# A change to a kernel

A Trainium2 kernel in raw Bass. Each change is traced through the code before it is run; then its result is given, and at the end why.

## The inputs

From the reference program:

~~~python
D_MODEL = 1024
BATCH = 1
SEQ = 256
DEPTH = 1
D_RNN = 1024
RNN_BLOCKS = 8
RNN_BW = D_RNN // RNN_BLOCKS
CONV_W = 4
LRU_C = 8.0
N_HEADS = 8
HEAD_DIM = 128
D_ATTN = N_HEADS * HEAD_DIM
MOBA_BLOCK = 256
MOBA_TOPK = 3
Q_CHUNK = 32
N_BRANCH = 2
D_FF = 2816
FFN_CONV_W = 3
D_IN = 2 * D_RNN + 3 * D_ATTN + N_BRANCH * D_MODEL
EPS = 1e-6
NEG = -1e30
ROPE_THETA = 10000.0
BLOCK = 128
HEAD_DIM_2 = 64
SWA_HEADS = 8
SWA_KV_HEADS = 2
SWA_GROUP = SWA_HEADS // SWA_KV_HEADS
WINDOW = 128
MLA_HEADS = 8
MLA_NOPE_DIM = 64
MLA_ROPE_DIM = 32
MLA_V_DIM = 64
MLA_QK_DIM = MLA_NOPE_DIM + MLA_ROPE_DIM
Q_LORA_RANK = 384
KV_LORA_RANK = 256
D_FF_2 = -(-8 * D_MODEL // (3 * 256)) * 256
IN_SIZES = [
    SWA_HEADS * HEAD_DIM_2,
    SWA_KV_HEADS * HEAD_DIM_2,
    SWA_KV_HEADS * HEAD_DIM_2,
    Q_LORA_RANK,
    KV_LORA_RANK,
    MLA_ROPE_DIM,
    D_MODEL,
    D_MODEL,
]
IN_WIDTH = int(sum(IN_SIZES))
IN_OFFSETS = [int(v) for v in np.cumsum(IN_SIZES)[:-1]]
def setup_inputs(seed=0):
    out = dict(first_inputs(seed))
    for name, value in second_inputs(seed + 1).items():
        if name != "x":
            out[name + "_2"] = value
    return out
def setup_inputs(seed=0):
    import zlib
    import numpy as np
    out = dict(_drawn_inputs(seed))
    spreads = {}
    factors = {'norm1_g': 6.286,
     'conv_b': 3.466,
     'b_r': 8.0,
     'b_i': 8.0,
     'q_norm_g': 8.0,
     'k_norm_g': 8.0,
     'norm2_g': 3.353,
     'ffn_conv_b': 8.0,
     'mix_norm_g_2': 8.0,
     'swa_sinks_2': 165.083,
     'q_norm_g_2': 8.0,
     'kv_norm_g_2': 8.0,
     'ffn_norm_g_2': 13.455,
     'final_norm_g_2': 23.969}
    for name, (base, spread) in spreads.items():
        noise = np.random.default_rng([zlib.crc32(name.encode()), seed]).standard_normal(out[name].shape)
        drawn = base * np.exp(spread * noise) if base else spread * noise
        out[name] = __import__('jax').numpy.asarray(drawn.astype(out[name].dtype))
    for name, factor in factors.items():
        out[name] = (out[name] * factor).astype(out[name].dtype)
    return out
~~~

## The kernel

This version passes the check below. Parts that the changes do not touch are left out, as marked.

~~~python
import numpy as np
import concourse.bass as bass
from concourse import mybir
from contextlib import ExitStack
P = 128
SEQ = 256
HALVES = SEQ // P
D = 1024
KD = D // P
FF = 2816
FT = FF // P
HEADS = 8
SLAB = 2048
# ... lines 14 to 55 left out
S2_SEQ, S2_GA, S2_UQ, S2_UKV, S2_GB = FFN1 + 33, FFN1 + 39, FFN1 + 43, FFN1 + 45, FFN1 + 46
S2_OSWA, S2_OMLA, S2_OUT = FFN1 + 50, FFN1 + 52, FFN1 + 54
# ... lines 58 to 68 left out
def half_strip(s):
    if S_GATE <= s < S_OUT:
        return (s - S_GATE) % 2
    if S2_GA <= s < S2_UQ or S2_GB <= s < S2_OSWA:
# ... lines 73 to 78 left out
def gate_strip(s):
# ... lines 80 to 83 left out
    if S2_GB <= s < S2_OSWA:
        return 2 + (s - S2_GB) // 2
    return None
def slab_columns(s):
    if PLAN[s][1] == "strip":
        return 4 * strip_width(s)
    return {"nope": 3 * HEADS * NOPE, "rope": 3 * HEADS * ROPE}.get(PLAN[s][1], SLAB)
def group_plan():
    groups = []
    for s, (_, kind, _) in enumerate(PLAN):
# ... lines 94 to 96 left out
        elif kind == "blocks":
            groups += [(s, i, "act") for i in range(8)]
        elif half_strip(s) is not None:
            groups += [(s, i, (None, "dve" if gate_strip(s) is None else "act")[half_strip(s)]) for i in range(HALVES)]
        elif S_Q <= s < S_GATE or S2_SEQ <= s < S2_GA:
            groups.append((s, 0, "act"))
        elif S2_UQ <= s < S2_UKV:
            groups += [(s, i, "dve" if (s, i) == (S2_UQ, 1) else "act") for i in range(2)]
        elif s == S2_UKV:
            groups += [(s, i, ("dve", "act")[i % 2]) for i in range(4)]
        elif S2_OSWA <= s < S2_OUT:
# ... lines 108 to 111 left out
GROUPS = group_plan()
GROUP_OF = {(s, i): g for g, (s, i, _) in enumerate(GROUPS)}
def bank_plan():
    banks, last, before = [], {}, []
    for g, (s, i, _) in enumerate(GROUPS):
        if half_strip(s) is not None:
# ... lines 118 to 121 left out
        if strip_of(s) is not None:
            b = None
        elif s < S_RI:
            b = s % 4
        elif s == S_RI:
            b = i % 4
        elif s in (S2_OSWA + 1, S2_OMLA + 1):
            b = 2 + i
        elif out_slab(s) is not None:
            b = ((3, 1) if s < FFN1 else (1, 3))[out_slab(s) % 2]
        elif s in (S2_UQ + 1, S2_UKV):
            b = (3, 2)[i] if s < S2_UKV else (0, 1, 3, 2)[i]
        else:
            b = g % 2
        before.append(last.get(b))
        banks.append(b)
        last[b] = g
    return banks, before
BANK, BEFORE = bank_plan()
def emptied(g):
    who = GROUPS[g][2]
    return who, sum(1 for x in GROUPS[:g + 1] if x[2] == who)
LAG_S, LAG_E, LAG_N, LAG_PT, LAG_PV = 1, 2, 3, 4, 5
def steps_at(s):
    return [s - S_GATE] if S_GATE <= s < S_PR + LAG_PV else []
PAIR_TURN = {1: 0, 2: 1, 3: 2}
PAIR_TURN_LATE = {4: 3}
ROPE_K_TURN, ROPE_Q_TURN = 3, 8
# ... lines 150 to 156 stand in the diff
    return S_GATE < s < S_PA or S2_GA < s < S2_OUT
def late_cut(s):
    return S2_UQ <= s <= S2_UKV
def unit_of(step):
    return step if 0 <= step < HEADS else None
def pair(p):
    return HEADS + p + 1
def program(nc, t):
    f32, f32r = mybir.dt.float32, mybir.dt.float32r
    ALU, ACT, AX = mybir.AluOpType, mybir.ActivationFunctionType, mybir.AxisListType.X
    with ExitStack() as ctx:
        def sb(name, shape, dt=f32):
            return ctx.enter_context(nc.sbuf_tensor(name, shape, dt))
        def sem(name):
# ... lines 171 to 178 left out
        pairs = [(ACT0[:, :, 0:SEQ], ACT0[:, :, SEQ:2 * SEQ]),
# ... lines 180 to 183 left out
        VV = sb("vv", [P, SLAB])
# ... lines 185 to 190 left out
        pT = sb("pT", [P, 2, 3 * P])
# ... lines 192 to 202 left out
        sinks = sb("sinks", [P, 2, HEADS])
        rowt = sb("rowt", [1, HEADS])
# ... lines 205 to 209 left out
        ssqk = sb("ssqk", [P, 2, HALVES, HEADS])
        rqk = sb("rqk", [P, 2, HALVES, HEADS])
        cq = sb("cq", [P, 2, HALVES, HEADS])
# ... lines 213 to 220 left out
        junk = pT[:, 0, :]
# ... lines 222 to 225 left out
        SQ = VV[:, :].rearrange("p (k n) -> p k n", k=KD)
        xrp = QK[:, 0:4 * (SEQ + KW - 1)].rearrange("p (b m n) -> p b m n", b=2, m=2)
        decay = VV[:, :].rearrange("p (k n) -> p k n", k=KD)
# ... lines 229 to 232 left out
        v_s = VV[:, :].rearrange("p (h d) -> p h d", h=HALVES)
# ... lines 234 to 240 left out
        vb = QK[:, HALVES * SEQ_COLS:HALVES * SEQ_COLS + HALVES * HEADS * VD].rearrange(
            "p (h d) -> p h d", h=HALVES)
        q_r = VV[:, 0:1024].rearrange("p (h d) -> p h d", h=HALVES)
        k_r = VV[:, 1024:1280].rearrange("p (h d) -> p h d", h=HALVES)
        q_m = XA[:, :].rearrange("p (n t) -> p n t", n=HEADS)
        k_m = GG[:, :].rearrange("p (n t) -> p n t", n=HEADS)
# ... lines 247 to 251 left out
        act_parts = [tuple(a[:, 2 * i:2 * i + 2, :] for a in pairs[1]) for i in range(2)]
        fing = XA[:, 0:D]
        outp = GG[:, :].rearrange("p (h d) -> p h d", h=HALVES)
        pp = [ctx.enter_context(nc.psum_tensor(f"pp{i}", [P, 2, 512], f32)) for i in range(4)]
        ps = [pp[i // 2][:, i % 2, :] for i in range(8)]
        UP, GATE = pp[3], pp[0]
        def strip_banks(strip):
            return (ps[6], ps[7]) if strip % 2 == 0 else (ps[4], ps[5])
        PST, PSS, PSPT, PSPV, PSA, PSB = ps[2], (ps[3], ps[7]), (ps[4], ps[6]), ps[5], ps[6], ps[7]
        PSM = (ps[6], ps[7], ps[4], ps[5])
        def out_pair(s):
            return pp[((1, 0) if s < FFN1 else (0, 1))[out_slab(s) % 2]]
        def gate_half(c, h):
            k = 4 * h + 2 * (c % 2)
            return (T0 if c < 2 else T1)[:, k:k + 2, :]
        def bank_halves(g):
            return ps[BANK[g]][:, :].rearrange("p (m n) -> p m n", m=2)
        def merged_bank(i):
            return PSM[i % 4][:, :].rearrange("p (m n) -> p m n", m=2)
        def merged_tiles(i):
            return slice(2 * (i % 4), 2 * (i % 4) + 2)
# ... lines 273 to 279 stand in the diff
        def sums_bank(n):
            return PSA if n == 0 else ps[3]
        first_in = [sem(f"first_in{i}") for i in range(len(FIRST_PIECES) + 2)]
        in_misc, in_fing, out_done = sem("in_misc"), sem("in_fing"), sem("out_done")
        raw_in = [sem(f"raw_in{i}") for i in range(RING)]
        hi_ready, lo_ready, down_used = sem("hi_ready"), sem("lo_ready"), sem("down_used")
        group_done = sem("group_done")
        bank_free = {"act": sem("bank_free_act"), "dve": sem("bank_free_dve")}
        act_step, dve_step, pool_step = sem("act_step"), sem("dve_step"), sem("pool_step")
        dve_loop = [sem("dve_loop0"), sem("dve_loop1")]
        sp_exp, consts, tap0 = sem("sp_exp"), sem("consts"), sem("conv_tap0")
        pool_small, first_used, dve_hi = sem("pool_small"), sem("first_used"), sem("dve_hi")
        sp_in, sp_ready = sem("sp_in"), sem("sp_ready")
        x_ready, first_hi, first_lo, row_T = sem("x_ready"), sem("first_hi"), sem("first_lo"), sem("rstd_row_T")
        h_hi, h_lo, sq_ready, ssum, rms_root, rstd_ready, rms_root2, rstd2_ready = (sem(n) for n in (
# ... lines 295 to 302 left out
        aT, aTe, aS, aM, aE, aN, aPT, aPTe, aPV, aH, aL = (sem(n) for n in (
# ... lines 304 to 307 left out
        rope_q, rope_ka, cq_ss, cq_r, cq_s, cq_T, cq_hi, cq_lo = (sem(n) for n in (
            "rope_q", "rope_ka", "cq_ss", "cq_r", "cq_scaled", "cq_T", "cq_hi", "cq_lo"))
# ... lines 310 to 319 left out
        U2_FREE = [emptied(GROUP_OF[(s, 0)])[1] for s in range(S2_SEQ, S2_GA)]
        ROOTS = {0: 1, 1: 2, 3: 3}
        CQ_ROUND = ((0, 1), (2, 3), (4,))
        def used_value(s):
# ... lines 324 to 326 left out
            if base <= s < base + 3 * STEPS:
                i = s - base
                n0 = 0 if base == FFN1 else STEPS
                if i < 2:
                    return group_done, GROUP_OF[(base, 0)] + i + 1
# ... lines 332 to 336 left out
                return group_done, GROUP_OF[(base, 0)] + 2 * (j + 1) + kind + 1
            return group_done, max(g for (x, _), g in GROUP_OF.items() if x == s) + 1
        def x_value(n, c):
# ... lines 340 to 343 left out
            return bank_free["dve"], emptied(GROUP_OF[((S_OUT if n == 1 else S2_OUT) + c // 2, 0)])[1]
# ... lines 345 to 397 left out
        def _(e):
# ... lines 399 to 403 left out
            def hi(slot, raw_v, used):
# ... lines 405 to 407 left out
                e.activation(whi[slot][:, :], raw[slot][:, :], ACT.Copy).then_inc(hi_ready, 1)
# ... lines 409 to 411 left out
            def free_bank(ins):
                ins.then_inc(bank_free["act"], 1)
            def norm_hi(n, gains, h_dst, chunks):
                for c in chunks:
                    e.wait_ge(*x_value(n, c))
                    e.activation(h_dst[:, c, :], X[:, c, :], ACT.Copy, scale=gains[:, c:c + 1]).then_inc(h_hi, 1)
# ... lines 418 to 425 left out
            def att(step):
                u = unit_of(step)
                if u is not None:
# ... lines 429 to 432 left out
                    e.activation(qT[:, b, :], PST[:, 0:SEQ], ACT.Copy)
                    e.activation(kT[:, b, :], PST[:, SEQ:2 * SEQ], ACT.Copy, scale=qkg[:, :]).then_inc(aTe, 1)
                u = unit_of(step - LAG_PT)
                if u is not None:
                    e.wait_ge(aPT, u + 1)
                    if u >= 2:
                        e.wait_ge(aPV, u - 1)
                    e.activation(pT[:, u % 2, :], PSPT[u % 2][:, 0:3 * P], ACT.Copy).then_inc(aPTe, 1)
                u = unit_of(step - LAG_PV)
                if u is not None:
                    e.wait_ge(aPV, u + 1)
                    e.activation(pairs[2][0][:, u, :], PSPV[:, 0:SEQ], ACT.Copy).then_inc(aH, 1)
                u = unit_of(step - LAG_E)
                if u is not None:
# ... lines 447 to 454 left out
            def pair_turned(p):
                e.wait_ge(aT, pair(p))
                e.wait_ge(aS, pair(p) - 1)
                if p == 0:
                    ins = e.activation(qkT[:, 0, :, :], PST[:, :].rearrange("p (i n) -> p i n", i=2), ACT.Copy)
                else:
                    ins = e.activation(qkT[:, 0, 0, :], PST[:, 0:SEQ], ACT.Copy)
                ins.then_inc(aTe, 1)
            def rope_key_out():
                e.wait_ge(rope_kT, 1)
                e.activation(k_m[NOPE:MLA_D, 0, :], PSKR, ACT.Copy).then_inc(rope_k0, 1)
                e.wait_ge(rope_k0, 1)
                e.dma_start(k_m[NOPE:MLA_D, 1:HEADS, :],
                            k_m[NOPE:MLA_D, 0:1, :].to_broadcast([ROPE, HEADS - 1, SEQ])).then_inc(rope_k_all, 16)
            def rope_query_out(r):
                e.wait_ge(rope_qT, 1)
                e.activation(q_m[NOPE:MLA_D, r:r + 5:4, :],
                             PSQR[ROPE * r:ROPE * r + ROPE, :].rearrange("p (j n) -> p j n", j=2),
# ... lines 473 to 483 stand in the diff
                for i in range(2):
                    for h, cols in ((0, slice(0, P)), (1, slice(P, 3 * P))):
                        ins = e.activation(x[:, i, cols], x[:, i, cols], ACT.Exp, bias=nb2[:, i, h:h + 1],
                                           scale=(64 if p < 4 else MLA_D) ** -0.5,
                                           accum_out=sums2[:, i, h:h + 1])
                if p < 4:
                    ins = e.activation(esink2[:, :, :], zs2[:, :, :], ACT.Exp)
                ins.then_inc(aE, 1)
            e.wait_ge(consts, 1)
            e.activation(finr[:, 0:1], epst[:, :], ACT.Sqrt)
            def hi_part(dst, src, done):
                e.activation(dst, src, ACT.Copy).then_inc(hi_ready if done else first_hi, 1)
            e.wait_ge(first_in[0], 16)
            for k in range(KD):
                norm_hi(0, pcol[:, G1:G1 + KD], pairs[0][0], (k,))
# ... lines 499 to 512 left out
            def xa_parts(s):
                e.wait_ge(xa_ready, s + 1)
                e.activation(pairs[1][0][:, 2 * s:2 * s + 2, :], xa[:, 2 * s:2 * s + 2, :], ACT.Copy).then_inc(xa_hi, 1)
            for s in range(S_XR, S_G):
                e.wait_ge(bank_free["dve"], s + 1)
# ... lines 518 to 530 left out
            for s in range(S_G, S_RI):
# ... lines 532 to 534 left out
                e.wait_ge(bank_free["dve"], s + 1)
                e.activation(gg[:, 2 * i:2 * i + 2, :], gg[:, 2 * i:2 * i + 2, :], ACT.Gelu_apprx_tanh).then_inc(g_ready, 1)
            for i in range(8):
                g = GROUP_OF[(S_RI, i)]
                e.wait_ge(group_done, g + 1)
                for m in range(2):
                    blk = 2 * (i % 4) + m
                    dst = (T0 if i < 4 else T1)[:, blk, :]
                    ins = e.activation(dst, ps[BANK[g]][:, SEQ * m:SEQ * m + SEQ], ACT.Tanh, scale=0.5,
# ... lines 544 to 547 left out
            e.wait_ge(bank_free["act"], 8)
# ... lines 549 to 555 left out
            def evac_strip(s, dst, col):
                g = GROUP_OF[(s, 0)]
                width = strip_width(s)
                e.wait_ge(group_done, g + 1)
                for h, bank in enumerate(strip_banks(strip_of(s))):
                    free_bank(e.activation(dst[:, h, col:col + width], bank[:, 0:width], ACT.Copy,
                                           scale=rstd_sq[:, h:h + 1]))
                e.wait_ge(bank_free["act"], emptied(g)[1])
# ... lines 564 to 595 left out
            e.wait_ge(bank_free["act"], emptied(GROUP_OF[(S_GATE - 1, 0)])[1])
            def gate(s, h):
                g = GROUP_OF[(s, h)]
# ... lines 599 to 602 left out
            def turned_hi(i):
                e.wait_ge(m_T, i + 1)
                e.activation(pairs[0][0][:, merged_tiles(i), :], merged_bank(i), ACT.Copy).then_inc(m_hi, 1)
            for s in range(S_GATE, FFN1):
# ... lines 607 to 616 left out
                if s >= S_OUT:
                    i = s - S_OUT
                    norm_hi(1, pcol[:, G2:G2 + KD], pairs[2][0], (2 * i, 2 * i + 1))
# ... lines 620 to 625 left out
            def ffn(which, base, n0, func):
                g_up = GROUP_OF[(base, 0)]
                free0 = emptied(g_up)[1]
                def cross(j, i, dst, banks):
                    e.wait_ge(group_done, j * 2 + (g_up + i + 1))
                    e.activation(dst, banks[:, :, SEQ:2 * SEQ], ACT.Copy).then_inc(f_cross, 1)
                def post(j, pre_a, pre_b, pre_c, last=False):
# ... lines 633 to 648 left out
                    e.activation(act_parts[last][0], actf, ACT.Copy).then_inc(f_hi, 1)
# ... lines 650 to 662 left out
            def rows(c, h):
                e.wait_ge(down_bank, 2 * c + h + 1)
                e.activation(outp[:, h, 512 * c:512 * c + 512], ps[2 + 2 * h + c][:, :], ACT.Copy).then_inc(rows_out, 1)
            rows(0, 0)
            rows(0, 1)
            norm_hi(2, pcol[:, MIXG:MIXG + KD], pairs[0][0], (0, 1))
            rows(1, 0)
            rows(1, 1)
            norm_hi(2, pcol[:, MIXG:MIXG + KD], pairs[0][0], (2, 3))
# ... lines 672 to 674 left out
            norm_hi(2, pcol[:, MIXG:MIXG + KD], pairs[0][0], range(4, KD))
# ... lines 676 to 684 left out
            e.wait_ge(bank_free["act"], U2_FREE[5])
# ... lines 686 to 692 left out
            def cq_parts(r):
                e.wait_ge(cq_T, r + 1)
                for c in CQ_ROUND[r]:
                    e.activation(pairs[1][0][:, c, :], PSCQ[r][:, SEQ * (c % 2):SEQ * (c % 2) + SEQ],
                                 ACT.Copy, scale=pcol[:, QLG + c:QLG + c + 1]).then_inc(cq_hi, 1)
            def uq_evac(s, i):
                g = GROUP_OF[(s, i)]
                e.wait_ge(group_done, g + 1)
                if s > S2_UQ:
                    free_bank(e.activation(qrr[:, i, :], ps[BANK[g]][:, 0:HEADS * ROPE], ACT.Copy))
                elif i == 0:
                    for dst, src in nope_parts(q_m, ps[BANK[g]], i):
                        ins = e.activation(dst, src, ACT.Copy)
                    free_bank(ins)
            def kv_evac(i):
                g = GROUP_OF[(S2_UKV, i)]
                e.wait_ge(group_done, g + 1)
                if i < 2:
                    for dst, src in nope_parts(k_m, ps[BANK[g]], i):
                        ins = e.activation(dst, src, ACT.Copy)
                else:
                    ins = e.activation(vb[:, i - 2, :], ps[BANK[g]][:, :], ACT.Copy)
                free_bank(ins)
            for s in range(S2_GA, FFN2):
                turn, late_turn, scores, probs, values = pairs_at(s)
                if turn is not None:
                    pair_turned(turn)
                if s - S2_GA == ROPE_K_TURN + 1:
                    rope_key_out()
# ... lines 722 to 729 stand in the diff
                    pair_exp(PAIR_S[S2_UQ + 1 - S2_GA])
                    kv_evac(1)
                    pre(s + 2)
                if S2_UQ <= s < S2_UKV:
                    uq_evac(s, 0)
                if late_turn is not None:
                    pair_turned(late_turn)
                if s == S2_UQ:
                    pre(s + 2)
                if probs is not None:
                    pair_probs(probs)
                if s == S2_GA + 1:
                    cq_parts(0)
                    cq_parts(1)
                if s == S2_GA + 2:
                    cq_parts(2)
                if S2_UQ <= s < S2_UKV:
                    uq_evac(s, 1)
                if s == S2_UKV:
                    kv_evac(3)
                gated = gate_strip(s) is not None and half_strip(s)
                if gated:
                    gate(s, 0)
                if scores is not None and s != S2_UQ + 1:
# ... lines 754 to 762 left out
                if s >= S2_OUT:
                    i = s - S2_OUT
                    norm_hi(3, pcol[:, FFNG:FFNG + KD], pairs[2][0], (2 * i, 2 * i + 1))
# ... lines 766 to 769 left out
            def square_sum(h, c):
                e.wait_ge(down_bank, 4 + 2 * h + c + 1)
                e.activation(VV[:, 0:512], ps[2 + 2 * h + c][:, :], ACT.Square,
# ... lines 773 to 785 left out
            e.activation(outp[:, 1, 0:512], outp[:, 1, 0:512], ACT.Copy, scale=finr[:, 1:2]).then_inc(y_scaled, 1)
# ... lines 787 to 789 left out
        def _(e):
# ... lines 791 to 827 left out
            def normed(g, dst):
                e.wait_ge(group_done, g + 1)
                e.tensor_tensor(dst, ps[BANK[g]][:, :].rearrange("p (m n) -> p m n", m=2), bc2(rstd_bc[:, :], 2),
                                ALU.mult).then_inc(bank_free["dve"], 1)
            def att(step):
                u, un, ul = (unit_of(step - lag) for lag in (LAG_S, LAG_N, LAG_PV))
                if un is not None:
# ... lines 835 to 839 left out
                if u is not None:
# ... lines 841 to 847 left out
                if ul is not None:
                    e.wait_ge(aH, ul + 1)
                    e.tensor_tensor(pairs[2][1][:, ul, :], PSPV[:, 0:SEQ], pairs[2][0][:, ul, :].bitcast(f32),
                                    ALU.subtract).then_inc(aL, 1)
            def pair_norm(p):
                e.wait_ge(aE, pair(p))
# ... lines 854 to 861 left out
            def pair_max(p):
                e.wait_ge(aS, pair(p))
                e.wait_ge(aPT, pair(p) - 2)
                x = soft[p % 2][:, 0:2, :]
                mask = masks[:, 1 if p < 4 else 0, :].unsqueeze(1).to_broadcast([P, 2, 3 * P])
                link(e.tensor_tensor(x, PSS2[:, :, 0:3 * P], mask, ALU.add))
                e.reduce_max(mx2[:, :, 0], x[:, :, 0:P], AX)
                link(e.reduce_max(mx2[:, :, 1], x[:, :, P:3 * P], AX))
                if p < 4:
                    sink, minus = (sinks[:, i, :].rearrange("p (i c) -> p i c", i=2)[:, :, p:p + 1].to_broadcast(
                        [P, 2, 2]) for i in range(2))
                    link(e.scalar_tensor_tensor(nb2[:, :, :], mx2[:, :, :], -(64 ** -0.5), minus, ALU.mult, ALU.min))
                    e.tensor_tensor(zs2[:, :, :], nb2[:, :, :], sink, ALU.add).then_inc(aM, 1)
                else:
# ... lines 876 to 882 stand in the diff
                e.memset(xrp[:, b, :, 0:KW - 1], 0.0)
            e.memset(ones[:, :], 1.0).then_inc(consts, 1)
            e.wait_ge(first_in[0], 16)
            def lo_part(slot, cols, src, i, done):
                if i:
                    e.wait_ge(*((hi_ready, slot + 1) if done else (first_hi, i)))
                e.tensor_tensor(wlo[slot][:, cols], src, whi[slot][:, cols].bitcast(f32),
                                ALU.subtract).then_inc(lo_ready if done else first_lo, 1)
            e.tensor_copy(whi[0][:, 0:512], chunks[:, 0, SEQ:]).then_inc(dve_hi, 1)
            e.wait_ge(dve_hi, 1)
            for k in range(KD):
                norm_lo(0, pcol[:, G1:G1 + KD], pairs[0][1], pairs[0][0], (k,))
                lo_part(k // 4, slice(512 * (k % 4), 512 * (k % 4) + 512), chunks[:, k, SEQ:], k - k // 4, k % 4 == 3)
            for i in range(2):
# ... lines 897 to 919 left out
            for s in range(S_XR, S_G):
                if s >= 2:
                    e.wait_ge(xa_ready, s - 1)
                normed(GROUP_OF[(s, 0)], xrp[:, s % 2, :, KW - 1:])
# ... lines 924 to 927 left out
            for s in range(S_G, S_RI):
                i = s - S_G
                normed(GROUP_OF[(s, 0)], gg[:, 2 * i:2 * i + 2, :])
# ... lines 931 to 952 left out
            e.wait_ge(bank_free["act"], emptied(GROUP_OF[(S_RI, 7)])[1])
# ... lines 954 to 969 left out
            for s in range(S_Q, S_GATE):
# ... lines 971 to 982 left out
                if s == S_V + 1:
                    e.wait_ge(sink_T, 1)
                    link(e.tensor_copy(sinks[:, 0, :], PST[:, 8:8 + HEADS]))
# ... lines 986 to 990 left out
                    for h in range(HALVES):
                        kk = k_s[:, h, :].rearrange("p (n d) -> p n d", n=HEADS)
                        ins = e.tensor_tensor(kk, kk, ssqk[:, 1, h, :].unsqueeze(2).to_broadcast([P, HEADS, P]),
# ... lines 994 to 997 left out
            def branch(s, h, quarters=False):
                g = GROUP_OF[(s, h)]
                if s < S_OUT:
                    strip, last_gate = (s - S_PR) // 2, S_PR - 1
                else:
                    strip = s - S2_OSWA
                    last_gate = (S2_UQ if strip < 2 else S2_OSWA) - 1
                dst = gate_half(strip, h)
                e.wait_ge(bank_free["act"], emptied(GROUP_OF[(last_gate, 1)])[1])
                e.wait_ge(group_done, g + 1)
                if not quarters:
                    e.scalar_tensor_tensor(dst, dst, 1.0, bank_halves(g), ALU.add,
                                           ALU.mult).then_inc(bank_free["dve"], 1)
                    e.wait_ge(bank_free["dve"], emptied(g)[1])
                    return
                for q in range(2):
                    last = e.scalar_tensor_tensor(dst[:, q, :], dst[:, q, :], 1.0, bank_halves(g)[:, q, :], ALU.add,
                                                  ALU.mult)
                    if q:
                        last.then_inc(bank_free["dve"], 1)
                        e.wait_ge(bank_free["dve"], emptied(g)[1])
# ... lines 1019 to 1021 left out
            def merge(c, h, q=None):
                a, b = (x if q is None else x[:, q, :] for x in (gate_half(c, h), gate_half(2 + c, h)))
                e.tensor_tensor(a, a, b, ALU.add).then_inc(merged, 1)
            def turned_lo(i):
                e.wait_ge(m_hi, i + 1)
                e.tensor_tensor(pairs[0][1][:, merged_tiles(i), :], merged_bank(i),
                                pairs[0][0][:, merged_tiles(i), :].bitcast(f32), ALU.subtract).then_inc(m_lo, 1)
            def residual(s, i):
                g = GROUP_OF[(s, 0)]
# ... lines 1031 to 1033 left out
                e.scalar_tensor_tensor(x, out_pair(s)[:, :, SEQ:2 * SEQ], 0.5, x, ALU.mult, ALU.add).then_inc(
                    bank_free["dve"], 1)
            for s in range(S_GATE, FFN1):
# ... lines 1037 to 1055 left out
                if S_OUT <= s < FFN1:
# ... lines 1057 to 1059 left out
                    norm_lo(1, pcol[:, G2:G2 + KD], pairs[2][1], pairs[2][0], (2 * i, 2 * i + 1))
# ... lines 1061 to 1067 left out
            def ffn(which, base, n0, n):
                g_up = GROUP_OF[(base, 0)]
                free0 = emptied(g_up)[1]
# ... lines 1071 to 1082 left out
                def post(j, pre_a, pre_b, pre_c, last=False):
                    state[0] = 0
                    dst = upn[:, :, FKW - 1:] if which == 1 else cv
                    both_parts(dst, UP, j, 0).then_inc(bank_free["dve"], 1)
                    e.wait_ge(bank_free["dve"], j * 2 + free0)
# ... lines 1088 to 1105 left out
                    both_parts(gt, GATE, j, 1).then_inc(bank_free["dve"], 1)
                    e.wait_ge(bank_free["dve"], j * 2 + (free0 + 1))
# ... lines 1108 to 1134 left out
            for c in range(2):
                add_rows(2 * c)
                add_rows(2 * c + 1)
                norm_lo(2, pcol[:, MIXG:MIXG + KD], pairs[0][1], pairs[0][0], range(4 * c, 4 * c + 4))
# ... lines 1139 to 1141 left out
            def rope_queries(a):
                if a == 0:
                    e.wait_ge(in_misc, 16 * 7)
                    e.wait_ge(bank_free["act"], U2_FREE[1])
# ... lines 1146 to 1172 left out
            def cq_parts(r):
                e.wait_ge(cq_hi, (2, 4, 5)[r])
                for c in CQ_ROUND[r]:
                    e.scalar_tensor_tensor(pairs[1][1][:, c, :],
                                           PSCQ[r][:, SEQ * (c % 2):SEQ * (c % 2) + SEQ],
                                           pcol[:, QLG + c:QLG + c + 1],
                                           pairs[1][0][:, c, :].bitcast(f32), ALU.mult,
                                           ALU.subtract).then_inc(cq_lo, 1)
            def kv_evac(i):
                g = GROUP_OF[(S2_UKV, i)]
                e.wait_ge(group_done, g + 1)
                if i < 2:
                    for dst, src in nope_parts(k_m, ps[BANK[g]], i):
                        ins = e.tensor_copy(dst, src)
                else:
                    ins = e.tensor_copy(vb[:, i - 2, :], ps[BANK[g]][:, :])
                ins.then_inc(bank_free["dve"], 1)
            def uq_evac():
                g = GROUP_OF[(S2_UQ, 1)]
                e.wait_ge(group_done, g + 1)
                for dst, src in nope_parts(q_m, ps[BANK[g]], 1):
                    ins = e.tensor_copy(dst, src)
                ins.then_inc(bank_free["dve"], 1)
            def rope_query_out(r):
                e.wait_ge(rope_qT, 1)
                e.tensor_copy(q_m[NOPE:MLA_D, r:r + 5:4, :],
                              PSQR[ROPE * r:ROPE * r + ROPE, :].rearrange("p (j n) -> p j n", j=2)).then_inc(rope_q_dve, 1)
            for s in range(S2_GA, FFN2):
                _, _, scores, _, values = pairs_at(s)
                normal = PAIR_N.get(s - S2_GA)
# ... lines 1203 to 1210 stand in the diff
                    kv_evac(0)
                    pre(s + 1)
                if S2_OSWA <= s < S2_OMLA:
                    branch(s, 0)
                if scores is not None:
                    pair_max(scores)
                if early_att(s) and not late_cut(s) and s < S2_OUT - 1:
                    pre(s + 2)
                if s == S2_GA + 1:
                    cq_parts(0)
                    cq_parts(1)
                if s == S2_GA + 2:
                    cq_parts(2)
                if s == S2_UKV:
# ... lines 1225 to 1228 left out
                if s in (S2_UQ, S2_UKV):
                    pre(s + 2)
                if S2_OSWA <= s < S2_OMLA:
# ... lines 1232 to 1245 left out
                if S2_OUT <= s < FFN2:
# ... lines 1247 to 1252 left out
                    norm_lo(3, pcol[:, FFNG:FFNG + KD], pairs[2][1], pairs[2][0], (2 * i, 2 * i + 1))
# ... lines 1254 to 1264 left out
            def out_bank(h, c):
                cols = slice(512 * c, 512 * c + 512)
                e.scalar_tensor_tensor(outp[:, h, cols], ps[2 + 2 * h + c][:, :], finr[:, h:h + 1],
# ... lines 1268 to 1272 left out
            e.tensor_tensor(outp[:, 1, 0:512], ps[4][:, :], fing[:, 0:512], ALU.mult).then_inc(y_gained, 1)
# ... lines 1274 to 1276 left out
        def _(e):
# ... lines 1278 to 1281 left out
            for s in range(S_XR, S_G):
                e.wait_ge(xa_hi, s + 1)
                e.tensor_tensor(pairs[1][1][:, 2 * s:2 * s + 2, :], xa[:, 2 * s:2 * s + 2, :],
                                pairs[1][0][:, 2 * s:2 * s + 2, :].bitcast(f32), ALU.subtract).then_inc(xa_lo, 1)
            e.wait_ge(group_done, GROUP_OF[(S_RI, 7)] + 1)
            for m in range(KD):
                ya = rnn_t[:, 2 + m % 2, :]
                e.wait_ge(ya_ready, m + 1)
                e.tensor_copy(pairs[1][0][:, m, :], ya).then_inc(ya_hi, 1)
                e.wait_ge(ya_hi, m + 1)
                e.tensor_tensor(pairs[1][1][:, m, :], ya, pairs[1][0][:, m, :].bitcast(f32),
# ... lines 1293 to 1315 left out
            e.wait_ge(bank_free["act"], U2_FREE[3])
# ... lines 1317 to 1321 left out
            e.wait_ge(bank_free["act"], U2_FREE[5])
# ... lines 1323 to 1327 left out
            for h in range(HALVES):
                e.wait_ge(bank_free["act"], emptied(GROUP_OF[(S2_UQ + 1, h)])[1])
                src = qrr[:, h, :].rearrange("p (n d) -> p n d", n=HEADS)
                rotate(src[:, :, 0:16], src[:, :, 16:32], src[:, :, 0:16], src[:, :, 16:32],
                       ropeB[:, 0, h, :], ropeB[:, 1, h, :], HEADS, 16, rope_mq if h else None)
        @block.tensor
        def _(e):
            def three(out, lhs, rhs, first, last, between=None):
                e.matmul(out, lhs[0], rhs[0], start=first, stop=False, skip_group_check=True)
                if between:
                    between()
                e.matmul(out, lhs[0], rhs[1], start=False, stop=False, skip_group_check=True)
                return e.matmul(out, lhs[1], rhs[0], start=False, stop=last, skip_group_check=True)
            def bank_ready(g):
                s, i = GROUPS[g][:2]
# ... lines 1343 to 1352 stand in the diff
            def weights(slot, k, cols, width):
                return tuple(w[slot][:, width * k:width * (k + 1)][:, cols] for w in (whi, wlo))
            def always(k):
                pass
            def feature_tiles(out, slot, kk, width, act, tiles, k0=0, ready=always):
                for k in range(kk):
                    ready(k)
                    for n, (c, o) in enumerate(tiles):
                        ins = three(out[:, o:o + SEQ], weights(slot, k, slice(c, c + P), width),
                                    (act[0][:, k0 + k, :], act[1][:, k0 + k, :]), n == 0 and k == 0, k == kk - 1)
                return ins
            def feature_pairs(out, slot, ready, act=ACT2):
                for k in range(KD):
                    ready(k)
                    w = [weights(slot, k, slice(P * m, P * m + P), WIDE) for m in range(2)]
                    for m in range(2):
                        e.matmul(out[:, m, :], w[m][0], act[:, k, :], start=k == 0, stop=False, skip_group_check=True)
                    for m in range(2):
                        ins = e.matmul(out[:, m, 0:SEQ], w[m][1], act[:, k, 0:SEQ], start=False, stop=k == KD - 1,
                                       skip_group_check=True)
# ... lines 1373 to 1381 left out
            def strips(s, act, ready):
                strip, half = strip_of(s), PLAN[s][2][1]
                width = strip_width(s)
                if half == 0 and strip >= 2:
                    e.wait_ge(bank_free["act"], emptied(GROUP_OF[(s - 3, 0)])[1])
# ... lines 1387 to 1393 left out
            def sums(n):
                e.wait_ge(sq_fold, n + 1)
                if n == 2:
                    for h in range(HALVES):
                        for i in range(2):
                            ins = e.matmul(sums_bank(n)[:, h:h + 1], SQ[:, i, P * h:P * h + P], ones[:, 0:1],
                                           start=(h, i) == (0, 0), stop=(h, i) == (1, 1), skip_group_check=True)
# ... lines 1401 to 1405 left out
            def att(step):
                u = unit_of(step)
                if u is not None:
                    if u >= 1:
                        e.wait_ge(aTe, u)
# ... lines 1411 to 1419 left out
                if u is not None:
                    e.wait_ge(aTe, u + 1)
# ... lines 1422 to 1424 left out
                    if u == 1:
                        e.wait_ge(bank_free["act"], emptied(GROUP_OF[(S_GATE - 3, 0)])[1])
# ... lines 1427 to 1430 left out
                if u is not None:
                    e.wait_ge(aN, u + 1)
                    if u >= 2:
                        e.wait_ge(aPTe, u - 1)
# ... lines 1435 to 1438 left out
                if u is not None:
                    e.wait_ge(aPTe, u + 1)
                    if u >= 1:
                        e.wait_ge(aL, u)
                    v = [v_s[:, h, P * u:P * u + P] for h in range(2)]
                    e.matmul(PSPV[:, 0:SEQ], v[0], pT[:, u % 2, 0:SEQ], start=True, stop=False,
                             skip_group_check=True)
                    e.matmul(PSPV[:, P:SEQ], v[1], pT[:, u % 2, SEQ:3 * P], start=False, stop=True,
                             skip_group_check=True).then_inc(aPV, 1)
            def pair_turn(p):
                e.wait_ge(aTe, pair(p) - 1)
                if p == 0:
                    e.wait_ge(rope_q, 2)
                    e.wait_ge(rope_ka, 1)
                    e.wait_ge(bank_free["act"], emptied(GROUP_OF[(S2_GA - 1, 0)])[1])
# ... lines 1454 to 1461 left out
            def rope_key_turn():
                e.wait_ge(rope_k, 1)
                e.wait_ge(aTe, pair(2))
# ... lines 1465 to 1467 left out
            def rope_query_turn():
                e.wait_ge(rope_mq, 1)
                who, n = emptied(GROUP_OF[(S2_UKV, 2)])
                e.wait_ge(bank_free[who], n)
# ... lines 1472 to 1476 left out
            def pair_scores(p):
                if p < 4:
                    e.wait_ge(aTe, pair(p))
                if p == 4:
                    for i in range(4):
                        who, n = emptied(GROUP_OF[(S2_UKV, i)])
                        e.wait_ge(bank_free[who], n)
                    e.wait_ge(rope_k_all, 16)
                    e.wait_ge(rope_q_act, 1)
                    e.wait_ge(rope_q_dve, 1)
                if p == 5:
                    e.wait_ge(rope_q_act, 2)
                    e.wait_ge(rope_q_dve, 2)
                e.wait_ge(aM, pair(p) - 1)
                for cols, mine, keys in ((slice(0, P), slice(0, P), slice(0, P)),
                                         (slice(P, 3 * P), slice(P, SEQ), slice(0, SEQ))):
                    for i in range(2):
                        if p < 4:
                            q, k = (qkT[64 * i:64 * i + 64, 0, c, :] for c in range(2))
                        else:
                            q, k = (x[0:MLA_D, 2 * (p - 4) + i, :] for x in (q_m, k_m))
                        ins = e.matmul(PSS2[:, i, cols], q[:, mine], k[:, keys], start=True, stop=True)
# ... lines 1499 to 1507 stand in the diff
                        ins = e.transpose(PSPT2[:, o:o + P], soft[p % 2][:, i, P * j:P * j + P], ident[:, :])
# ... lines 1509 to 1514 stand in the diff
                            v = u2[:, h, OFF_VA + 64 * i:OFF_VA + 64 * i + 64]
# ... lines 1516 to 1523 stand in the diff
                if turn is not None:
# ... lines 1525 to 1532 stand in the diff
                    rope_key_turn()
                if turn is not None:
                    pair_turn(turn)
                if scores is not None:
                    pair_scores(scores)
                if probs is not None:
                    pair_turn_probs(probs)
            def merge_ready(block, k):
                if k in (2, 3):
                    merge_turn(2 * block + 1, (k - 2,))
                e.wait_ge(m_lo, 4 * block + k // 2 + 1)
            def merge_turn(n, parts=(0, 1)):
                c = n % 2
                for part in parts:
# ... lines 1547 to 1553 left out
            def half_strips(s, act, ready, hook):
                half = half_strip(s)
                for h in range(HALVES):
                    g = GROUP_OF[(s, h)]
# ... lines 1558 to 1570 left out
                    for k in range(4):
                        if h == 0:
                            ready(4 * half + k)
                        ins = three(ps[BANK[g]][:, :], tuple(a[:, 4 * half + k, P * h:P * h + P] for a in act),
# ... lines 1575 to 1577 left out
            def slab(s, act, layout="feature", ready=always, hook=None):
# ... lines 1579 to 1582 left out
                if half_strip(s) is not None:
# ... lines 1584 to 1589 left out
                for i in range(n):
                    g = GROUP_OF[(s, i)]
                    bank_ready(g)
                    out = ps[BANK[g]]
# ... lines 1594 to 1611 left out
                    elif out_slab(s) is not None:
                        ins = feature_pairs(out_pair(s), slot, at, ACT0)
                    elif layout == "feature" and kind == "cols":
                        ins = feature_tiles(out, slot, KD, WIDE, act, [(0, 0), (P, SEQ)], ready=at)
                    elif S2_OSWA <= s < S2_OUT:
                        ins = positions(out, slot, 4, 512, act, slice(0, 512), [(i, 0)],
                                        k0=4 if s >= S2_OMLA else 0, ready=at)
                    elif kind == "nope" or (kind == "kv" and i < 2):
                        ins = feature_tiles(out, slot, 3 if kind == "nope" else 2, HEADS * NOPE, act,
                                            [(2 * P * i, 0), (2 * P * i + P, SEQ)], k0=0 if kind == "nope" else 3,
                                            ready=at)
                    elif kind == "rope":
                        ins = positions(out, slot, 3, HEADS * ROPE, act, slice(0, HEADS * ROPE), [(i, 0)], ready=at)
                    else:
                        ins = positions(out, slot, 2, HEADS * VD, act, slice(0, HEADS * VD), [(i - 2, 0)], k0=3,
                                        ready=at, w0=2)
                    ins.then_inc(group_done, 1)
            def first_pair():
                for k in range(KD):
                    slot, last = k // 4, k == KD - 1
                    tiles = [(ps[m // 2][:, SEQ * (m % 2):SEQ * (m % 2) + SEQ],
# ... lines 1633 to 1635 left out
                    for m, (out, w) in enumerate(tiles):
                        e.matmul(out, w[0], pairs[0][0][:, k, :], start=k == 0 and m % 2 == 0, stop=False,
                                 skip_group_check=True)
                    e.wait_ge(h_lo, k + 1)
                    for out, w in tiles:
                        e.matmul(out, w[0], pairs[0][1][:, k, :], start=False, stop=False, skip_group_check=True)
                    e.wait_ge(*((lo_ready, slot + 1) if k % 4 == 3 else (first_lo, k - k // 4 + 1)))
                    for m, (out, w) in enumerate(tiles):
                        ins = e.matmul(out, w[1], pairs[0][0][:, k, :], start=False, stop=last, skip_group_check=True)
# ... lines 1645 to 1649 left out
            for i in range(WARM):
                e.matmul(ps[5][:, 0:P], ones[:, :], ones[:, :], start=True, stop=True)
            first_pair()
            for s in range(S_XR + 2, FFN1):
                if s == S_G:
                    e.wait_ge(rstd_ready, 1)
                    for h in range(HALVES):
                        ins = e.matmul(PSB[:, h:h + 1], rstd_bc[0:1, P * h:P * h + P], ones[0:1, 0:1], start=True,
                                       stop=True, skip_group_check=True)
# ... lines 1659 to 1661 left out
                if s == S_V:
                    e.wait_ge(in_misc, 16 * 7)
                    e.wait_ge(rstd_ready, 1)
                    e.wait_ge(bank_free["act"], emptied(GROUP_OF[(S_RI, 7)])[1])
                    e.matmul(PST[:, 8:8 + HEADS], ones[0:1, :], rowt[:, :], start=True, stop=True).then_inc(sink_T, 1)
                ready = {
                    S_PR: lambda k: e.wait_ge(ya_lo, k + 1),
                    S_PR + 1: lambda k: e.wait_ge(ya_lo, k + 1),
                    S_PA: lambda k: e.wait_ge(aL, k + 1),
                    S_PA + 1: lambda k: e.wait_ge(aL, k + 1),
                    S_OUT: lambda k: merge_ready(0, k),
                }.get(s, always)
                act = pairs[1] if s == S_RI or S_PR <= s < S_PA else pairs[2] if S_PA <= s < S_OUT else pairs[0]
# ... lines 1675 to 1685 left out
            def ffn(which, base, n, n0):
                act = pairs[2]
                g_up = GROUP_OF[(base, 0)]
                free0 = emptied(g_up)[1]
                def turned():
                    for c in range(KD):
                        e.wait_ge(*x_value(n, c))
                        for h in range(HALVES):
                            e.matmul(ps[2 + 2 * h + c // 4][:, P * (c % 4):P * (c % 4) + P],
                                     X[:, c, P * h:P * h + P], ident[:, :], start=(c % 4 == 0), stop=False,
                                     is_transpose=True, skip_group_check=True)
# ... lines 1697 to 1700 left out
                def down(j, s, slot, first=False, last=False):
# ... lines 1702 to 1704 left out
                    for a in range(2):
                        for i in range(4):
                            if last and which == 1:
                                c, h, k = a, i // 2, i % 2
                            elif last:
# ... lines 1710 to 1712 left out
                            ins = three(ps[2 + 2 * h + c][:, :],
# ... lines 1714 to 1719 left out
                for i in range(2):
                    wide(0, base + i, (base + i) % RING, i,
                         (lambda: e.wait_ge(bank_free["dve"], free0 - 1)) if i else lambda: None,
# ... lines 1723 to 1725 left out
                def step(j, first=False):
                    s = j * 3 + (base - 1)
                    for i in range(2):
                        wide(j, s + i, (base + 2 + i) % RING, i,
                             lambda: e.wait_ge(bank_free["dve"], (j - 1) * 2 + (free0 + i)))
# ... lines 1731 to 1740 left out
            def cq_transposes(r):
                e.wait_ge(cq_s, 1)
                if r == 2:
                    e.wait_ge(cq_lo, 2)
# ... lines 1745 to 1750 left out
            for s in range(S2_SEQ, FFN2):
                ready = {
                    S2_SEQ: lambda k: (rows_turn(1) if k == 2 else None, e.wait_ge(h_lo, 2 * KD + k + 1)),
                    S2_SEQ + 1: lambda k: e.wait_ge(h_lo, 2 * KD + k + 1),
                    S2_UQ: lambda k: e.wait_ge(cq_lo, k + 1),
                    S2_UKV: lambda k: e.wait_ge(cq_lo, 3 + k + 1),
                    S2_OSWA: lambda k: e.wait_ge(aL, pair(k)),
                    S2_OMLA: lambda k: e.wait_ge(aL, pair(4 + k)),
# ... lines 1759 to 1763 left out
                act = pairs[1] if S2_UQ <= s <= S2_UKV else pairs[2] if S2_OSWA <= s < S2_OUT else pairs[0]
                slab(s, act, "position" if s < S2_GA or S2_UQ <= s <= S2_UKV else "feature", ready, hook)
            ffn(2, FFN2, 3, STEPS)
def packed_slab(s, inputs):
# ... lines 1768 to 1792 left out
    if kind in ("nope", "rope"):
        heads = w.reshape(QLAT, HEADS, MLA_D)[:, :, slice(0, NOPE) if kind == "nope" else slice(NOPE, MLA_D)]
        return rows(heads.reshape(QLAT, -1), 3).reshape(P, -1)
    if kind == "kv":
        heads = w.reshape(KVLAT, HEADS, NOPE + VD)
# ... lines 1798 to 1819 left out
    before = np.where(k > q, 0.0, NEG)
# ... lines 1821 to 1844 left out
~~~

## The check

Each version is built for the chip and then run in the instruction-level simulator with its race detector on. The run must end, and the outputs must be finite and agree with the reference within bounds. A version can fail by a data race, a semaphore race, a deadlock, NaN or inf, wrong values, a read of memory that it has not written, or a refusal by the build. The simulator fills memory that was never written with NaN and refuses most reads of bytes that still belong to an earlier tile.

## Change 1, to the kernel above

~~~diff
--- before.py
+++ after.py
@@ -150,7 +150,7 @@
 PAIR_S = {1: 0, 2: 1, 3: 2, 5: 3, 8: 4, 9: 5, 10: 6, 11: 7}
 PAIR_PT = {2: 0, 3: 1, 5: 2, 7: 3, 9: 4, 10: 5, 11: 6, 12: 7}
 PAIR_N = {2: 0, 3: 1, 4: 2, 9: 4, 10: 5, 11: 6, 12: 7}
-PAIR_PV = {3: 0, 4: 1, 6: 2, 8: 3, 10: 4, 11: 5, 12: 6, 13: 7}
+PAIR_PV = {4: (0, 1), 8: (2, 3), 11: (4, 5), 13: (6, 7)}
 def pairs_at(s):
     return tuple(table.get(s - S2_GA) for table in (PAIR_TURN, PAIR_TURN_LATE, PAIR_S, PAIR_PT, PAIR_PV))
 def early_att(s):
@@ -273,7 +273,8 @@
         PSS2 = pp[3]
         PSKR, PSQR = ps[2][0:ROPE, SEQ:2 * SEQ], ps[3]
         PSPT2 = pp[2][:, :, :].rearrange("p b n -> p (b n)")
-        PSPV2 = ps[5][:, SEQ:2 * SEQ]
+        PSPV2 = [ps[b][:, o:o + SEQ] for b, o in zip((5, 3, 5, 2, 5, 2, 5, 2), (SEQ, 0) * 4)]
+        pair_pT = pT, VV[:, 1280:2048].rearrange("p (u n) -> p u n", u=2)
         PSX = (ps[0], ps[1], ps[2], ps[3])
         PSCQ = (ps[3], ps[4], ps[3])
         soft = (sm, pr)
@@ -473,11 +474,11 @@
                              ACT.Copy).then_inc(rope_q_act, 1)
             def pair_probs(p):
                 e.wait_ge(aPT, pair(p))
-                e.wait_ge(aPV, pair(p) - 1)
-                e.activation(pT[:, :, :].rearrange("p u n -> p (u n)"), PSPT2[:, 0:6 * P], ACT.Copy).then_inc(aPTe, 1)
+                e.wait_ge(aPV, max(HEADS, pair(p) - 2))
+                e.activation(pair_pT[p % 2].rearrange("p u n -> p (u n)"), PSPT2[:, 0:6 * P], ACT.Copy).then_inc(aPTe, 1)
             def pair_hi(p):
                 e.wait_ge(aPV, pair(p))
-                e.activation(pairs[2][0][:, p, :], PSPV2, ACT.Copy).then_inc(aH, 1)
+                e.activation(pairs[2][0][:, p, :], PSPV2[p], ACT.Copy).then_inc(aH, 1)
             def pair_exp(p):
                 e.wait_ge(aM, pair(p))
                 x = soft[p % 2]
@@ -722,8 +723,8 @@
                 if s - S2_GA == ROPE_Q_TURN:
                     rope_query_out(0)
                     rope_query_out(2)
-                if values is not None:
-                    pair_hi(values)
+                for p in values or ():
+                    pair_hi(p)
                 if early_att(s) and s not in (S2_UQ, S2_UKV):
                     pre(s + 2)
                 if s == S2_UKV:
@@ -876,7 +877,7 @@
                     e.tensor_scalar(nb2[:, :, :], mx2[:, :, :], -(MLA_D ** -0.5), None, ALU.mult).then_inc(aM, 1)
             def pair_lo(p):
                 e.wait_ge(aH, pair(p))
-                e.tensor_tensor(pairs[2][1][:, p, :], PSPV2, pairs[2][0][:, p, :].bitcast(f32),
+                e.tensor_tensor(pairs[2][1][:, p, :], PSPV2[p], pairs[2][0][:, p, :].bitcast(f32),
                                 ALU.subtract).then_inc(aL, 1)
             e.memset(epst[:, :], EPS)
             for b in range(2):
@@ -1203,8 +1204,8 @@
                 if s - S2_GA == ROPE_Q_TURN:
                     rope_query_out(1)
                     rope_query_out(3)
-                if values is not None:
-                    pair_lo(values)
+                for p in values or ():
+                    pair_lo(p)
                 if normal is not None:
                     pair_norm(normal)
                 if s == S2_UKV:
@@ -1343,10 +1344,11 @@
                 if s in (S2_GA, S2_GA + 1):
                     e.wait_ge(bank_free["dve"], emptied(GROUP_OF[(FFN1, 2 * STEPS - 1)])[1])
                 elif s == S2_UQ + 1:
-                    e.wait_ge(*((aTe, pair(3)) if i else (cq_lo, 5)))
+                    e.wait_ge(*((aTe, pair(3)) if i else (aL, pair(1))))
                 elif s == S2_OSWA + 1:
                     e.wait_ge(rope_q_act, 2)
                     e.wait_ge(rope_q_dve, 2)
+                    e.wait_ge(aL, pair(5))
                 elif BEFORE[g] is not None:
                     who, n = emptied(BEFORE[g])
                     e.wait_ge(bank_free[who], n)
@@ -1499,9 +1501,11 @@
                 ins.then_inc(aS, 1)
             def pair_turn_probs(p):
                 e.wait_ge(aN, pair(p))
-                e.wait_ge(aL, pair(p) - 1)
+                e.wait_ge(aPTe, pair(p) - 1)
                 if p == 0:
                     e.wait_ge(cq_lo, 4)
+                elif p % 2 == 0:
+                    e.wait_ge(aL, pair(p) - 2)
                 for i in range(2):
                     for j in range(3):
                         o = P * (3 * i + j)
@@ -1509,6 +1513,13 @@
                 ins.then_inc(aPT, 1)
             def pair_values(p):
                 e.wait_ge(aPTe, pair(p))
+                if p == 1:
+                    e.wait_ge(cq_lo, 5)
+                elif p == 5:
+                    e.wait_ge(aL, pair(3))
+                elif p % 2:
+                    who, n = emptied(GROUP_OF[(S2_UKV, 3) if p == 3 else (S2_OSWA + 1, 0)])
+                    e.wait_ge(bank_free[who], n)
                 for h, mine, keys in ((0, slice(0, SEQ), slice(0, SEQ)), (1, slice(P, SEQ), slice(SEQ, 3 * P))):
                     for i in range(2):
                         if p < 4:
@@ -1516,8 +1527,8 @@
                         else:
                             c = P * (p - 4) + 64 * i
                             v = vb[:, h, c:c + 64]
-                        ins = e.matmul(PSPV2[64 * i:64 * i + 64, mine], v, pT[:, i, keys], start=h == 0, stop=h == 1,
-                                       skip_group_check=True)
+                        ins = e.matmul(PSPV2[p][64 * i:64 * i + 64, mine], v, pair_pT[p % 2][:, i, keys], start=h == 0,
+                                       stop=h == 1, skip_group_check=True)
                 ins.then_inc(aPV, 1)
             def pairs_first(s):
                 turn, _, _, _, values = pairs_at(s)
@@ -1525,8 +1536,8 @@
                     pair_turn(turn)
                 if s - S2_GA == ROPE_Q_TURN:
                     rope_query_turn()
-                if values is not None:
-                    pair_values(values)
+                for p in values or ():
+                    pair_values(p)
             def pairs_second(s):
                 _, turn, scores, probs, _ = pairs_at(s)
                 if s - S2_GA == ROPE_K_TURN:
~~~

### Trace

1. The hunks in order.
- `PAIR_PV`: values go from one pair per step to two, at offsets 4, 8, 11 and 13 from `S2_GA`.
- `PSPV2` becomes a list. Even p is `ps[5][:, 256:512]`, p=1 is `ps[3][:, 0:256]`, p=3, 5, 7 are `ps[2][:, 0:256]`. `pair_pT[0]` is `pT`, `pair_pT[1]` is `VV[:, 1280:2048]` split with `u=2`.
- ScalarE: `pair_probs` waits `aPV >= max(HEADS, pair(p)-2)` and writes `pair_pT[p % 2]`; `pair_hi` reads `PSPV2[p]` and is looped.
- VectorE: `pair_lo` reads `PSPV2[p]` and is looped.
- `bank_ready`: `cq_lo >= 5` becomes `aL >= pair(1)` for (`S2_UQ+1`, 0); `aL >= pair(5)` is added for `S2_OSWA+1`.
- `pair_turn_probs`: `aL >= pair(p)-1` becomes `aPTe >= pair(p)-1`, plus `aL >= pair(p)-2` for p = 2, 4, 6.
- `pair_values`: new bank waits for odd p, new output and moving operand, looped in `pairs_first`.

2. Numbers. `pair(p) = 9 + p`. Offsets from `S2_GA`: `S2_UQ` 4, `S2_UKV` 6, `S2_GB` 7, `S2_OSWA` 11, `S2_OMLA` 13, `S2_OUT` 15. `PSPT2[:, 0:768]` is all of `ps[4]` and `ps[5][:, 0:256]`, so it shares bank 5 with the even `PSPV2`. `bank_plan` gives (`S2_UQ+1`) banks 3, 2; `S2_UKV` banks 0, 1, 3, 2; `S2_OSWA+1` and `S2_OMLA+1` banks 2, 3.

3. Shape of `pair_pT[1]`. The slice `VV[:, 1280:2048]` has 768 columns, 2 x 384, which matches `pT` at `[P, 2, 3 * P]`. It ends at `SLAB` and starts where `k_r` ends at 1280. `pT.rearrange(...)` is now called on the handle without `[:, :, :]`; the printed lines do not show that form elsewhere, so it stays a minor open point.

4. Is the new moving operand legal? `pair_values` feeds `pair_pT[1][:, i, keys]` to the matmul with `v` from `u2` or `vb`. `VV = sb("vv", [P, SLAB])` and `pT = sb("pT", [P, 2, 3 * P])` both take the default `f32`, so the dtype is unchanged. The first layer already uses `v_s`, a view of `VV`, with `pT` in one matmul.

5. Who else holds `VV[:, 1280:2048]`? The first write is `pair_probs(1)` at offset 3. Other views over those bytes are `SQ`, `decay` and `v_s`. `v_s` is last read by the first layer's value matmuls, ordered by `aPV >= 9` (p=1: `max(8, 8) = 8`, which is the eighth of them). `SQ` is read in `sums(2)` at `SQ[:, i]` with i < 2, columns 0 to 511. The writers of `SQ` for the norms are left out. The layer-2 norm feeds `rstd_sq` used by `evac_strip` on ScalarE before this loop, and the later norm follows `S2_OUT` groups, which depend on `aL >= pair(7)` through `S2_OMLA`. Correction to the above: the wait value for p=1 is 8, not 9, and 8 suffices.

6. Reuse of the two probability buffers. `pair_probs(2)` waits `aPV >= 9`, the end of `pair_values(0)`, last reader of `pT`. p=3 waits 10, p=7 waits 14 = `pair(5)`. Each read waits `aPTe >= pair(p)`. Both directions are covered.

7. Bank 5, transposes against readers. `pair_turn_probs(p)` waits `aPTe >= pair(p)-1`, so the previous copy out of `PSPT2` is done. For p=2 (offset 5) it waits `aL >= 9`, so `pair_hi(0)` and `pair_lo(0)` have left bank 5. For p=3 (offset 7), the last bank-5 values are still p=0, already awaited by p=2. For p=4 (offset 9), `aL >= 11` covers p=2. p=5 (offset 10) follows p=4. p=6 (offset 11, second hook, after values 4 and 5) waits `aL >= 13` = `pair(4)`. p=7 follows it. No reader is left in the bank.

8. Bank 5, `pair_values(even p)` against the ScalarE copy of pair p+1. `pair_values(0)` at offset 4 waits only `aPTe >= 9`, the copy of pair 0. On TensorE, `pair_turn_probs(1)` was issued at offset 3, in `pairs_second`. ScalarE then runs `pair_probs(1)` after `aPT >= 10` and reads `PSPT2[:, 0:6 * P]`, including `ps[5][:, 0:256]`. Next TensorE writes `ps[5][:, 256:512]` on all 128 partitions. Does any wait between the two imply `aPTe >= 10`?
- Between them TensorE runs the rest of slab offset 3 and the start of slab `S2_UQ`. `pair_turn` is not called in `pairs_first` at offset 4, since `PAIR_TURN` has no key 4.
- `bank_ready` for (`S2_UQ`, 0) waits on `BEFORE[g]`, a gate group on the same parity bank. `S2_GA` holds groups for offsets 0 to 3; ScalarE calls `gate(s, 0)` at offset 3 after `pair_probs(1)`. If that is the group awaited, and the hook comes after it, the order is implied through `bank_free["act"]`.
- The placement of the hook and the bank choice for half strips are in lines left out.
Before the change this case could not arise: values p always waited on the newest copy, `aPTe >= pair(p)`.

9. The same at the other steps. Offset 8: `pair_values(2)` waits `aPTe >= 11`, while `pair_probs(3)` of offset 7 reads bank 5. Offsets 7 and 8 are the two halves of one gate strip; half 0 groups have reader `None`, so offset 7 yields no `gate` call and no `bank_free["act"]` increment after `pair_probs(3)`. `rope_query_turn`, just before, waits `rope_mq` (GpSimd, behind `uq_evac` of offset 5) and `emptied((S2_UKV, 2))`, a VectorE evacuation at offset 6. Neither follows `pair_probs(3)` on ScalarE. The `pre` calls precede it at offset 7: `pre(s + 2)` stands above `pair_probs`. `pre(10)` at offset 8 comes after `pair_hi(2)`. So no printed ScalarE increment after `pair_probs(3)` gates `pair_values(2)`. The Trainium skill, "PSUM — Partial Sum Buffer", states that a TensorE write and a ScalarE read in one bank and quadrant collide even at disjoint columns. The matmul into `ps[5][:, 256:512]` is unordered against the copy from `ps[5][:, 0:256]`. Offset 13 is alike in form, with `pair_probs(7)` at offset 12; offset 11 has `gate` at offset 10 as a possible cover.

10. Banks 3 and 2. `pair_values(1)` waits `cq_lo >= 5`, the last `PSCQ` read; (`S2_UQ+1`, 0) then waits `aL >= 10`. `pair_values(3)` waits on `kv_evac(3)`, the last bank-2 group; p=5 waits `aL >= 12`; `S2_OSWA+1` waits `aL >= 14`; p=7 waits on `branch(S2_OSWA+1, 0)`. (`S2_OMLA+1`, 0) reuses bank 2 after slab `S2_OMLA`, whose `ready` reaches `aL >= pair(7)`. `rope_key_turn` and `pair_turned(3)` in bank 2 finish before offset 8 through ScalarE order ahead of `kv_evac(3)`.

11. Deadlock. ScalarE at offset 4 blocks in `pair_hi(1)` until `pair_values(1)`, which needs `aPTe >= 10` (offset 3) and `cq_lo >= 5` (offset 2). At offset 13, p=7 needs a VectorE `branch` of offset 12, ahead of `pair_lo(6)`. No cycle shows in the printed lines.

12. Weighing. Shapes, dtypes and banks 2 and 3 close. The even `pair_values` waits one copy short of the newest reader of bank 5, and at offset 8 no printed wait fills the gap. The missing order holds on every schedule, so the forecast is a PSUM bank race, at offset 4 or at latest offset 8.

Verdict before the run: it fails with a data race (chance of passing: 30 in 100).

### Result

The version failed with a data race.

~~~text
PsumBankConflict: PSUM bank conflict (core 0): PE WRITE(pp2) and the earlier Activation READ(pp2) both use PSUM bank 5, partitions 0-31, and nothing orders them: the earlier instruction is Activation instruction #382 and engine PE is only synchronized with Activation instructions through #379.
Prior Instruction I-969 : ACT Activation wait:S[att_PV]>=10 out=[dt.float32@vv_set+1280:[[2048, 128], [1, 768]]] in=[dt.float32@pp2_set:[[1024, 128], [1, 768]], 0, 1, 0] func=ActivationFunctionType.Copy  update:S[att_PT_out]++1
Current Instruction I-4928 :  PE Matmult wait:S[att_PT_out]>=11 out=[dt.float32@pp2_set+768:[[1024, 64], [1, 256]]] in=[dt.float32@pT_set:[[768, 128], [1, 256]], dt.float32@qk_set+640:[[4096, 128], [1, 64]]] start_tensor_calc=True stop_tensor_calc=False tile_size=(128, 64) tile_position=(0, 0) 
~~~

## Trying a fix

Step 9 found this: Activation #382 is `pair_probs(3)` (`S[att_PV]>=10`, output `vv_set+1280`), and the PE write at `pp2_set+768` is `pair_values(2)`, waiting `S[att_PT_out]>=11`. Every even pair needs its odd partner's copy, `pair(p | 1)`; offsets 4, 11 and 13 share the slip.

~~~diff
--- before.py
+++ after.py
@@ -1513,5 +1513,5 @@
                 ins.then_inc(aPT, 1)
             def pair_values(p):
-                e.wait_ge(aPTe, pair(p))
+                e.wait_ge(aPTe, pair(p | 1))
                 if p == 1:
                     e.wait_ge(cq_lo, 5)
~~~

`pair_values(2)` now waits for count 12, so the copy out of bank 5 ends before the matmul. The odd pair's copy stands one step earlier on ScalarE and needs only `aPV >= pair(p) - 1` for even p, so no cycle arises. Later uses of banks 2 and 3, and left-out users of `VV[:, 1280:2048]`, could still hide a second fault, but their printed waits hold, so passing is likely. Chance of passing: 82 in 100.

The patched version passed the check.

The run confirms the fix at offset 8; no run tested offsets 4, 11 and 13 alone, and the patched version was not run on a chip. "share the slip" holds for the wait's form: offset 4 drew no report. "needs only `aPV >= pair(p) - 1`" omits that copy's wait on its own transposes, which for the odd partner of an even p is `aPT >= pair(p) + 1`; those transposes also stand one step earlier on TensorE, so no cycle follows. The patch cures the fault: the overlap of even values with the odd copy that it removes is the one that the shared bank forbids, and the two-pair steps stay.

## Why change 1 failed

The rule comes from the Trainium skill, "PSUM — Partial Sum Buffer": a TensorE write and a ScalarE read in one bank and 32-partition quadrant collide even at disjoint columns. Before the change, `e.wait_ge(aL, pair(p) - 1)` held the next transposes, and their copy, until the previous pair's values had left the bank.

A chip would be harmed whenever the two overlap in time (not run): the skill page gives status 1004 and wrong read data.

The trace in hindsight. Step 9 decided it. Step 5 wrote "ordered by `aPV >= 9`"; the value is `max(8, 8)` = 8, corrected within the step.

The runs settle step 3: `rearrange` on `pT` builds. Offset 4 (step 8) comes earlier on TensorE and was not reported, so it is likely covered by another wait. The failing run did not reach offsets 11 and 13; the patched version passes through them with the longer wait. Banks 2 and 3 (step 10) stand unchanged in the patched version.

Steps 5 (`SQ` writers), 8 (hook place, half-strip banks) and 9 (the second-layer `half_strip` value) rested on left-out lines.

To carry over. When a change alters where a TensorE write stands among the ScalarE or VectorE accesses of the same PSUM bank and 32-partition quadrant, check that some chain of waits orders it with each of those reads and writes, not only with the producer of its own operand.
